# A change to a kernel

A Trainium2 kernel in raw Bass. Each change is traced through the code before it is run; then its result is given, and at the end why.

## The inputs

From the reference program:

~~~python
D_MODEL = 1024
BATCH = 1
SEQ = 1024
DEPTH = 1
N_HEADS = 8
HEAD_DIM = 64
N_KV_HEADS = 2
GROUP = N_HEADS // N_KV_HEADS
ATTN_WIDTH = N_HEADS * HEAD_DIM
KV_WIDTH = 2 * N_KV_HEADS * HEAD_DIM
N_NSA_BRANCHES = 3
CMP_BLOCK = 32
CMP_STRIDE = 16
CMP_HIDDEN = 64
SEL_BLOCK = 64
SEL_TOP_N = 16
WINDOW = 512
Q_BLOCK = 128
POOL_GROUPS = 4
POOL_GROUP_DIM = 128
POOL_WIDTH = POOL_GROUPS * POOL_GROUP_DIM
POOL_WINDOWS = (2, 4, 8, 16)
N_MIXERS = 2
D_FF = 4 * D_MODEL
IN_WIDTH = ATTN_WIDTH + N_NSA_BRANCHES * KV_WIDTH + N_NSA_BRANCHES * N_HEADS + POOL_WIDTH + N_MIXERS * D_MODEL
EPS = 1e-6
NEG = -1e30
FORCE = 1e6
kernel_name = "nsa_pool_gated_hybrid"
_drawn_inputs = setup_inputs
def setup_inputs(seed: int = 0) -> dict:
    key = jax.random.key(seed)
    ks = jax.random.split(key, 16)
    def nrm(k, shape, fan_in):
        return jax.random.normal(k, shape, jnp.float32) * (fan_in ** -0.5)
    def gain(k, shape):
        return 1.0 + 0.02 * jax.random.normal(k, shape, jnp.float32)
    return {
        "x": jax.random.normal(ks[0], (BATCH, SEQ, D_MODEL), jnp.float32),
        "norm1_g": gain(ks[1], (DEPTH, D_MODEL)),
        "w_in": nrm(ks[2], (DEPTH, D_MODEL, IN_WIDTH), D_MODEL),
        "cmp_pe": 0.02 * jax.random.normal(ks[3], (DEPTH, 2, CMP_BLOCK, HEAD_DIM), jnp.float32),
        "cmp_w1": nrm(ks[4], (DEPTH, 2, CMP_BLOCK, HEAD_DIM, CMP_HIDDEN), CMP_BLOCK * HEAD_DIM),
        "cmp_w2": nrm(ks[5], (DEPTH, 2, CMP_HIDDEN, HEAD_DIM), CMP_HIDDEN),
        "w_attn_proj": nrm(ks[6], (DEPTH, ATTN_WIDTH, D_MODEL), ATTN_WIDTH),
        "w_pool": nrm(ks[7], (DEPTH, POOL_GROUPS, POOL_GROUP_DIM, POOL_GROUP_DIM), POOL_GROUP_DIM),
        "pool_scale": gain(ks[8], (DEPTH, POOL_WIDTH)),
        "w_pool_proj": nrm(ks[9], (DEPTH, POOL_WIDTH, D_MODEL), POOL_WIDTH),
        "w_out": nrm(ks[10], (DEPTH, D_MODEL, D_MODEL), D_MODEL),
        "norm2_g": gain(ks[11], (DEPTH, D_MODEL)),
        "w_ff1": nrm(ks[12], (DEPTH, D_MODEL, D_FF), D_MODEL),
        "w_ff2": nrm(ks[13], (DEPTH, D_FF, D_MODEL), D_FF),
        "final_g": gain(ks[14], (D_MODEL,)),
    }
def setup_inputs(seed=0):
    import zlib
    import numpy as np
    out = dict(_drawn_inputs(seed))
    spreads = {}
    factors = {'norm1_g': 4.742,
     'cmp_pe': 200.0,
     'pool_scale': 18.338,
     'norm2_g': 13.312,
     'final_g': 23.653}
    for name, (base, spread) in spreads.items():
        noise = np.random.default_rng([zlib.crc32(name.encode()), seed]).standard_normal(out[name].shape)
        drawn = base * np.exp(spread * noise) if base else spread * noise
        out[name] = __import__('jax').numpy.asarray(drawn.astype(out[name].dtype))
    for name, factor in factors.items():
        out[name] = (out[name] * factor).astype(out[name].dtype)
    return out
~~~

## The kernel

This version passes the check below. Parts that the changes do not touch are left out, as marked.

~~~python
import concourse.bass as bass
from concourse import mybir
from contextlib import ExitStack
def hybrid_trunk(nc, x, norm1_g, w_in, cmp_pe, cmp_w1, cmp_w2, w_attn_proj, w_pool, pool_scale,
                 w_pool_proj, w_out, norm2_g, w_ff1, w_ff2, final_g, out):
    f32 = mybir.dt.float32
    f32r = mybir.dt.float32r
    ALU = mybir.AluOpType
    ACT = mybir.ActivationFunctionType
    P = 128
    S, D = x.shape[1], x.shape[2]
    KT = D // P
    TT = S // P
    HALF = 512
    FF = w_ff1.shape[2]
    HEADS, HD, GROUPS = 8, 64, 2
    GR = HEADS // GROUPS
    WIN_TILES = 512 // P
    NCMP, CSTRIDE, CBLOCK = 63, 16, 32
    CP = 64
    NEG = -1e30
    EPS = 1e-6
    O_GATE = HEADS * HD + 3 * 2 * GROUPS * HD
# ... lines 24 to 27 left out
    U_POOL, U_GATE, U_KC, U_VC, U_KS, U_VS, U_KW, U_VW, U_Q = 0, 4, 5, 6, 7, 8, 9, 10, 11
    N1 = 15
    NZ = N1
# ... lines 31 to 35 left out
    N_MISC = 19
# ... lines 37 to 44 left out
    with ctx:
        def sem(name):
            return ctx.enter_context(nc.semaphore(name))
        START = (nc.sbuf_base + 63) // 64 * 64
        END = nc.sbuf_usable_end
        cursor = [START]
# ... lines 51 to 55 left out
        def place(name, shape, dt=f32):
            off = cursor[0]
            cursor[0] += size_of(shape)
            assert cursor[0] <= END, (name, cursor[0] - END)
            return nc.alloc_sbuf_tensor_at(name, shape, dt, offset=off)
# ... lines 61 to 65 left out
        ident = place("ident", [P, P])
        ones = place("ones", [P, P])
        gcol = place("gcol", [P, 2 * KT + 4])
        g1, g2, psc = gcol[:, 0:KT], gcol[:, KT:2 * KT], gcol[:, 2 * KT:]
        qscale = place("qscale", [P, N1])
        ssum = place("ssum", [P, TT])
        msq = place("msq", [P, TT])
        rms = place("rms", [P, TT])
        rstd = place("rstd", [P, TT])
        gates = place("gates", [P, TT, HEADS, 3])
        cvalid = place("cvalid", [P, 1])
        mx = place("mx", [P, 2, GR, 3])
        nb = place("nb", [P, 2, GR, 3])
        esum = place("esum", [P, 2, GR, 3])
        rs = place("rs", [P, 2, GR, 3])
        ARENA = cursor[0]
        kS = place("kS", [P, GROUPS, S], f32r)
        kW = place("kW", [P, GROUPS, S], f32r)
# ... lines 84 to 90 stand in the diff
        REGION = cursor[0]
        ORDER = [7, 1, 6, 2, 5, 3, 4, 0]
        ITER = [(g, i) for g in range(GROUPS) for i in ORDER]
        NIT = len(ITER)
        def n_slc(i):
            return (i + 1) * P
        def n_win(i):
            return min(i + 1, WIN_TILES + 1) * P
        def n_row(i):
            return n_slc(i) + n_win(i) + CP
# ... lines 101 to 115 stand in the diff
        xt = place("xt", [P, TT, D])
        after_x = cursor[0]
        cw1 = place("cw1", [P, 2, CBLOCK // 2, HD])
# ... lines 119 to 125 stand in the diff
        cursor[0] = REGION
        up = place("up", [P, 4, PAD + S])
        tA = place("tA", [P, PAD + S])
        tB = place("tB", [P, PAD + S])
        icnt = place("icnt", [P, 4, PAD])
# ... lines 131 to 137 stand in the diff
        gtd = place("gtd", [NG, S])
        pe2 = place("pe2", [P, 2, CBLOCK // 2])
        cb = place("cb", [HD, 2])
        cu = place("cu", [HD, 2, P])
        cv = place("cv", [HD, P])
        cz = place("cz", [HD, P])
        kcs = place("kcs", [P, P])
        cursor[0] = ARENA
        yhi = place("yhi", [P, 4, S], f32r)
        ohi = place("ohi", [P, 4, S], f32r)
        olo = place("olo", [P, 4, S], f32r)
        ylo = place("ylo", [P, 4, S], f32r)
        RAW = cursor[0]
        xT = place("xT", [P, KT, S])
        TAIL = cursor[0]
        xr = place("xr", [P, 2, D])
        mg = place("mg", [P, 2, 2, HALF])
        mt = place("mt", [P, 2, HALF])
        ct = place("ct", [P, 2, HALF])
        cursor[0] = QUERIES - size_of([P, 2, S])
        oraw = [None, place("oraw1", [P, 2, S])]
        oraw[0] = place("oraw0", [P, 2, S])
        assert RAW <= QUERIES - size_of([P, 2, S]) and cursor[0] <= TAIL
        cursor[0] = ARENA
        h2hi = place("h2hi", [P, KT, S], f32r)
        h2lo = place("h2lo", [P, KT, S], f32r)
        assert cursor[0] == RAW
        cursor[0] = TAIL
# ... lines 166 to 171 left out
        cursor[0] = ARENA
# ... lines 173 to 179 left out
        proj = nc.dram_tensor("proj_scratch", [N1 * P, S], f32).ap()
# ... lines 181 to 192 left out
        st_proj = [sem("st_proj0"), sem("st_proj1")]
# ... lines 194 to 198 left out
        misc, misc_ev = sem("misc"), sem("misc_ev")
        k_hi, v_hi, gate_tanh = sem("k_hi"), sem("v_hi"), sem("gate_tanh")
        gelu_arg, gelu_tanh = sem("gelu_arg"), sem("gelu_tanh")
        k_ready = sem("k_ready")
        q_in = [sem("q_in0"), sem("q_in1")]
        q_hi, q_lo = sem("q_hi"), sem("q_lo")
        s_slc, s_win, m_slc, m_win = sem("s_slc"), sem("s_win"), sem("m_slc"), sem("m_win")
# ... lines 206 to 225 left out
        def proj_col(n):
            return O_POOL + P * n if n < U_GATE else O_GATE if n == U_GATE else O_GATE - 6 * P + P * (n - U_KC) if n < U_Q \
                else P * (n - U_Q)
        first_block = [0]
        for g, i in ITER:
            first_block.append(first_block[-1] + len(blocks(i)))
        BLOCK_SHARE = (0, 4, 8, 12, 16)
# ... lines 233 to 235 left out
        def chunk(it, r):
            b = blocks(ITER[it][1])
            lo, hi = [round(len(b) * c / 16) for c in BLOCK_SHARE[r:r + 2]]
            return [(first_block[it] + k, k, *b[k]) for k in range(lo, hi)]
        Z_STEPS = 2 * KT - 2
        def branch_cols(i):
            a, b = n_slc(i), n_slc(i) + n_win(i)
            return (0, a), (a, b), (b, b + CP)
# ... lines 244 to 253 left out
        def _(sp):
            def load(n, src, slot):
                sp.wait_ge(w_hi, n - 1)
                sp.wait_ge(w_lo, n - 1)
                sp.dma_start(wraw[:, slot], src).then_inc(w_raw[slot], 16)
            for lo, src in ((0, norm1_g), (KT, norm2_g), (2 * KT, pool_scale)):
                rows = src[0].rearrange("(k p) -> k p", p=P)
                sp.dma_start(grow[lo:lo + rows.shape[0]], rows).then_inc(const_in, 16)
# ... lines 262 to 271 left out
            def load_unit(n):
                if n < N1:
# ... lines 274 to 276 left out
                    load(n, w_in_u[:, :, bass.ds(O_MERGE + (q % 2) * D + (q // 2) * P, P)], n % 2)
                else:
                    load_ab(n, n % 2, n - N3)
            def load_parts(n, slot, low, high):
                sp.wait_ge(w_hi, n - 1)
                sp.wait_ge(w_lo, n - 1)
                sp.dma_start(wraw[:, slot, 0:4], low).then_inc(w_raw[slot], 16)
                sp.dma_start(wraw[:, slot, 4:8], high).then_inc(w_raw[slot], 16)
            def load_ab(n, slot, m):
                load_parts(n, slot, w_ap_u[:, :, bass.ds(P * m, P)], w_pp_u[:, :, bass.ds(P * m, P)])
            def rows(unit):
                sp.wait_ge(st_proj[unit % 2], 16 * (unit // 2 + 1))
                return proj[unit * P:(unit + 1) * P, :]
            def load_shifted(dst, unit, s):
                src = rows(unit).rearrange("(g d) t -> d g t", d=HD)
                sp.dma_start(dst[0:HD], src).then_inc(s, 16)
                sp.dma_start(dst[HD:P, :, 0:S - 1], src[:, :, 1:S]).then_inc(s, 16)
            def load_twice(dst, unit, s):
# ... lines 295 to 300 stand in the diff
                sp.wait_ge(ev[0], n + 1)
                sp.wait_ge(ev[1], n + 1)
                sp.dma_start(proj[n * P:(n + 1) * P, :], stage[:, n % 2]).then_inc(st_proj[n % 2], 16)
                if n == U_GATE:
                    for unit in range(4):
                        src = rows(unit)
                    sp.wait_ge(pad_ready, 1)
                    sp.dma_start(up[:, :, PAD:], proj[0:4 * P, :].rearrange("(k p) t -> p k t", p=P)).then_inc(u_in, 16)
                    sp.dma_start(wp[:], w_pool[0].rearrange("g c d -> c g d")).then_inc(pool_w_in, 16)
                if n == U_KC:
                    sp.dma_start(gtd[:], rows(U_GATE)[0:NG]).then_inc(gate_in, 16)
                if n == U_VC:
                    load_shifted(ldA, U_KC, kc_in)
                if n == U_KS:
                    load_shifted(ldB, U_VC, vc_in)
                if n == 9:
                    sp.wait_ge(misc, 3)
                    sp.dma_start(ldA[:, 0], rows(U_VS)).then_inc(vs_in, 16)
                if n == 10:
                    sp.wait_ge(misc, 5)
                    load_twice(ldB, U_KS, ks_in)
                if n == 11:
                    sp.dma_start(ldA[:, 1], rows(U_VW)).then_inc(vw_in, 16)
# ... lines 324 to 338 stand in the diff
            def store_o(it):
                g, i = ITER[it]
                sp.wait_ge(o_ready, it + 1)
                dst = oscr[g * GR * HD:(g + 1) * GR * HD, i * P:(i + 1) * P].rearrange("(r d) t -> d r t", d=HD)
# ... lines 343 to 351 stand in the diff
                if 1 <= it <= Z_STEPS:
                    store_z(it, 1)
                if it >= 1:
                    store_o(it - 1)
                if it + 2 < NIT:
                    load_q(it + 2)
                if it < Z_STEPS:
                    load_unit(NZ + it + 4)
                    store_z(it + 1, 0)
            def load_o(g):
                for s in range(2):
                    sp.wait_ge(st_o[s], 16 * (NIT // GROUPS // 2) * (g + 1))
                sp.dma_start(oraw[g][:], oscr[g * 2 * P:(g + 1) * 2 * P, :].rearrange("(k p) t -> p k t", p=P)).then_inc(o_in[g], 16)
            zscr_m = zscr.rearrange("(m z p) t -> m p z t", z=2, p=P)
            def load_gates(m, peeled):
                for h in range(2):
                    if not peeled:
# ... lines 369 to 371 left out
            def load_x(t, peeled, slot):
                if not peeled:
                    sp.wait_ge(xr_t, t - 1)
                sp.dma_start(xr[:, slot], x[0, bass.ds(P * t, P), :]).then_inc(xr_in[slot], 16)
            sp.wait_ge(s_win, GR * NIT)
# ... lines 377 to 420 left out
        def _(pool):
# ... lines 422 to 431 left out
            for j in range(4):
                for side in range(2):
                    last = pool.memset(qscale[side * HD:(side + 1) * HD, U_Q + j:U_Q + j + 1],
                                       2.0 ** (2 * j + side + 1) * HD ** -0.5)
            last.then_inc(consts, 1)
            def h_low(t):
                pool.wait_ge(h_hi, t + 1)
                nc.gpsimd.tensor_tensor(alo[:, :, t * P:(t + 1) * P], hraw[:, t % 2],
                                        ahi[:, :, t * P:(t + 1) * P].bitcast(f32), ALU.subtract).then_inc(h_lo, 1)
# ... lines 441 to 446 left out
            link(pool.iota(TC[:], pattern=[[-P, TT], [CSTRIDE, CP]], base=CBLOCK - 1, channel_multiplier=-1,
# ... lines 448 to 452 left out
            link(pool.affine_select(out=TC[:], in_=TC[:], compare_op=ALU.is_ge, fill=NEG, base=-(CBLOCK - 1),
                                    pattern=[[P, TT], [-CSTRIDE, CP]], channel_multiplier=1))
            link(pool.affine_select(out=TW[:, 0:P], in_=TW[:, 0:P], compare_op=ALU.is_gt, fill=NEG, base=0,
                                    pattern=[[1, P]], channel_multiplier=-1))
            link(pool.memset(TC[:, :, NCMP:CP], NEG))
# ... lines 458 to 468 left out
            pool.memset(chid[:, :, :, NCMP:CP], 0.0).then_inc(consts, 1)
# ... lines 470 to 483 left out
        def _(act):
            def split_hi(n, slot, raw_count, first=False):
                act.wait_ge(w_raw[slot], raw_count)
                if not first:
                    act.wait_ge(u_done, 2 * (n - 1))
                nc.scalar.activation(whi[:, slot], wraw[:, slot], ACT.Copy).then_inc(w_hi, 1)
# ... lines 490 to 492 left out
            def h_high(t):
                act.wait_ge(hraw_ready, t + 1)
                nc.scalar.activation(ahi[:, :, t * P:(t + 1) * P], hraw[:, t % 2], ACT.Copy).then_inc(h_hi, 1)
# ... lines 496 to 509 left out
            def evac_proj(n, slot, col, reuse=None):
                act.wait_ge(u_done, 2 * n + 1)
                if reuse is not None:
                    act.wait_ge(st_proj[slot], reuse)
                nc.scalar.activation(stage[:, slot, 0:HALF], psU[:, 2 * slot], ACT.Copy, scale=qscale[:, col]).then_inc(ev[0], 1)
            act.wait_ge(consts, 1)
            act.wait_ge(h_lo, TT)
            step = [0]
            def wait_misc(s):
                assert s == step[0] + 1, (s, step)
                step[0] = s
                act.wait_ge(misc, s)
            def gelu_tanh_of(b):
                act.wait_ge(gelu_arg, b + 1)
                nc.scalar.activation(cz[:, 0:GROUPS * NCMP], cv[:, 0:GROUPS * NCMP], ACT.Tanh, scale=GELU_C).then_inc(gelu_tanh, 1)
            def value_hi(s, vt, q):
                act.wait_ge(misc, s)
                ps = psX[:, (s - 1) % 4].rearrange("p (t g d) -> p t g d", t=4, g=GROUPS)
                nc.scalar.activation(vt[:, 4 * q:4 * q + 4, :, 0:HD], ps, ACT.Copy).then_inc(v_hi, 1)
# ... lines 529 to 536 stand in the diff
                if n == 9:
                    gelu_tanh_of(1)
                if n == 11:
                    value_hi(15, vS, 0)
                    value_hi(16, vS, 1)
                    key_hi(kS, ldB, ks_in)
                if n == 12:
                    act.wait_ge(misc, 17)
                    nc.scalar.activation(gate_t[:], psX[:, 16 % 4, 0:TT * NG], ACT.Tanh, scale=0.5).then_inc(gate_tanh, 1)
                    value_hi(18, vW, 0)
# ... lines 547 to 557 stand in the diff
                if k == 0:
                    act.wait_ge(nb_ready, it * GR + r + 1)
                nc.scalar.activation(PB[it % 2][:, r, lo:hi], PB[it % 2][:, r, lo:hi], ACT.Exp,
                                     scale=2.0 ** -(g * GR + r + 1), bias=nb[:, it % 2, r, k:k + 1],
                                     accum_out=esum[:, it % 2, r, k:k + 1]).then_inc(exp_done, 1)
            def prob_hi(B, kind):
                rows = CP if kind == "cmp" else P
                act.wait_ge(t_done, B + 1)
                if B >= 2:
                    act.wait_ge(pv_done, B - 1)
                nc.scalar.activation(pth[0:rows, B % 2], psX[0:rows, B % 2], ACT.Copy).then_inc(pt_hi, 1)
            def out_half(it):
                act.wait_ge(pv_done, first_block[it + 1])
                if it >= 1:
                    act.wait_ge(o_ready, it)
                nc.scalar.activation(otmp[:], psX[HD:P, 2], ACT.Copy).then_inc(o_half, 1)
            def gate_hi(q, h):
                act.wait_ge(u_done, 2 * (NZ + q) + h + 1)
                if q:
# ... lines 577 to 589 stand in the diff
                        gate_hi(it, 1)
                    if r == 0 and it < Z_STEPS:
                        split_hi(NZ + it + 2, (NZ + it) % 2, raw_need(NZ + it + 2))
                    if r == 2 and it < Z_STEPS:
                        gate_hi(it + 1, 0)
                    if r == 2 and it + 2 < NIT:
                        query_hi(it + 2)
                    todo = chunk(it, r)
                    for k in range(max(len(todo), 3)):
                        if k < len(todo):
                            prob_hi(todo[k][0], todo[k][2])
                        if k < 3 and it + 1 < NIT:
                            exponentials(it + 1, r, k)
                out_half(it)
            def part_hi(dst, src):
                nc.scalar.activation(dst, src, ACT.Copy).then_inc(yo_hi, 1)
            split_hi(N3, N3 % 2, raw_need(N3))
            for h in range(2):
                part_hi(yhi[:, :, h * HALF:(h + 1) * HALF], yraw[:, :, h * HALF:(h + 1) * HALF])
            gate_hi(2 * KT - 1, 0)
# ... lines 610 to 614 left out
            gate_hi(2 * KT - 1, 1)
            act.wait_ge(yo_lo, 5)
            def mixed(n, slot, m, t_slot, need, tile):
                split_hi(n + 1, (slot + 1) % 2, need)
                act.wait_ge(xr_t, m + 1)
                nc.scalar.activation(xT[:, 0:4, bass.ds(P * m, P)],
                                     psX[:, 2 * t_slot].rearrange("p (k t) -> p k t", k=4), ACT.Copy).then_inc(xT_a, 1)
                for h in range(2):
                    act.wait_ge(c_sum, 2 * m + h + 1)
                    nc.scalar.activation(ahi[:, bass.ds(m, 1), h * HALF:(h + 1) * HALF], ct[:, h:h + 1], ACT.Copy,
# ... lines 625 to 629 left out
            def out_evac(m):
                for h in range(2):
                    act.wait_ge(res[h], m + 1)
                    nc.scalar.activation(h2hi[:, bass.ds(m, 1), h * HALF:(h + 1) * HALF], xT[:, bass.ds(m, 1), h * HALF:(h + 1) * HALF],
                                         ACT.Copy, scale=g2[:, bass.ds(m, 1)]).then_inc(h2_hi, 1)
# ... lines 635 to 639 left out
            def up_evac(n, u, s, t):
# ... lines 641 to 643 left out
                for h in range(2):
                    act.wait_ge(rsq_ready, s + h + 1)
                    nc.scalar.activation(ahi[:, bass.ds(t, 1), h * HALF:(h + 1) * HALF], rsq[:, h:h + 1], ACT.Copy).then_inc(hid_hi, 1)
# ... lines 647 to 676 left out
        def _(dve):
# ... lines 678 to 682 left out
            def split_lo(n, slot):
                dve.wait_ge(w_hi, n + 1)
                nc.vector.tensor_tensor(wlo[:, slot], wraw[:, slot], whi[:, slot].bitcast(f32), ALU.subtract).then_inc(w_lo, 1)
# ... lines 686 to 714 left out
            def evac_proj(n, slot, col, reuse=None):
                dve.wait_ge(u_done, 2 * n + 2)
                if reuse is not None:
                    dve.wait_ge(st_proj[slot], reuse)
                nc.vector.tensor_scalar(stage[:, slot, HALF:], psU[:, 2 * slot + 1], qscale[:, col], None, ALU.mult).then_inc(ev[1], 1)
# ... lines 720 to 725 left out
            def pool_mix(k):
# ... lines 727 to 734 left out
                nc.vector.tensor_tensor(up[:, k, PAD:], dst[:, PAD:], up[:, k, PAD:], ALU.subtract).then_inc(pooled, 1)
                dve.wait_ge(pooled, k + 1)
            def take_y(s):
                k, h = s // 2, s % 2
                ps = wait_misc()
                nc.vector.tensor_scalar(yraw[:, k, h * HALF:(h + 1) * HALF], ps, psc[:, k:k + 1], None,
                                        ALU.mult).then_inc(misc_ev, 1)
            def value_lo(vt, q, count):
                ps = wait_misc().rearrange("p (t g d) -> p t g d", t=4, g=GROUPS)
                dve.wait_ge(v_hi, count)
                nc.vector.tensor_tensor(vt[:, 4 * q:4 * q + 4, :, HD:], ps, vt[:, 4 * q:4 * q + 4, :, 0:HD].bitcast(f32),
                                        ALU.subtract).then_inc(misc_ev, 1)
            def key_lo(b, dst, src):
                dve.wait_ge(k_hi, b + 1)
                nc.vector.tensor_tensor(dst[HD:P], src[HD:P], dst[HD:P].bitcast(f32), ALU.subtract).then_inc(k_ready, 1)
            n2 = GROUPS * NCMP
            def hidden(b):
                ps = wait_misc()
                link(nc.vector.tensor_scalar(cu[:, b, 0:n2], ps[0:HD, 0:n2], cb[:, b:b + 1], None, ALU.add))
                link(nc.vector.tensor_tensor(cv[:, 0:n2], cu[:, b, 0:n2], cu[:, b, 0:n2], ALU.mult))
                link(nc.vector.tensor_scalar(cv[:, 0:n2], cv[:, 0:n2], 0.044715, 1.0, ALU.mult, ALU.add))
                nc.vector.tensor_tensor(cv[:, 0:n2], cv[:, 0:n2], cu[:, b, 0:n2], ALU.mult).then_inc(gelu_arg, 1)
                dve.wait_ge(gelu_tanh, b + 1)
                nc.vector.scalar_tensor_tensor(out=chid[:, b, :, 0:NCMP], in0=cz[:, 0:n2].rearrange("p (g c) -> p g c", g=GROUPS),
                                               scalar=1.0, in1=cu[:, b, 0:n2].rearrange("p (g c) -> p g c", g=GROUPS),
                                               op0=ALU.add, op1=ALU.mult).then_inc(misc_ev, 1)
            def compressed(b):
                ps = wait_misc()[:, 0:P]
                if b == 0:
                    link(nc.vector.tensor_scalar(kcs[:], ps, 0.5, None, ALU.mult))
                    link(nc.vector.tensor_copy(kC[:].rearrange("p g c -> p (g c)"), kcs[:]))
                    nc.vector.tensor_tensor(kC[HD:P].rearrange("p g c -> p (g c)"), kcs[HD:P],
                                            kC[HD:P].rearrange("p g c -> p (g c)").bitcast(f32), ALU.subtract).then_inc(misc_ev, 1)
                else:
                    link(nc.vector.tensor_scalar(kcs[0:CP], ps[0:CP], 0.5, None, ALU.mult))
# ... lines 770 to 777 stand in the diff
                    nc.vector.reciprocal(icnt[:], icnt[:]).then_inc(icnt_ready, 1)
                    dve.wait_ge(icnt_ready, 1)
                if n == 5:
                    dve.wait_ge(u_in, 16)
                    pool_mix(0)
                    pool_mix(1)
                if n == 6:
                    ps = wait_misc()
                    nc.vector.tensor_copy(pe2[:].rearrange("p b j -> p (b j)"), ps[:, 0:CBLOCK]).then_inc(misc_ev, 1)
                    pool_mix(2)
                if n == 7:
                    ps = wait_misc()
                    nc.vector.tensor_copy(cb[:], ps[0:HD, 0:2]).then_inc(misc_ev, 1)
                    pool_mix(3)
                if n == 8:
                    dve.wait_ge(consts, 2)
                    hidden(0)
                if n == 9:
                    compressed(0)
                    hidden(1)
                if n == 10:
                    compressed(1)
                    for s in range(4):
                        take_y(s)
                if n == 11:
                    for s in range(4, 8):
                        take_y(s)
                    value_lo(vS, 0, 1)
                    value_lo(vS, 1, 2)
                    key_lo(0, kS, ldB)
                if n == 12:
                    wait_misc()
                    dve.wait_ge(gate_tanh, 1)
                    link(nc.vector.tensor_scalar(gates[:].rearrange("p t h b -> p (t h b)"), gate_t[:], 1.0, 0.5, ALU.add, ALU.mult))
                    nc.vector.tensor_scalar(gates[:, 0, :, 0:1], gates[:, 0, :, 0:1], cvalid[:, 0:1], None, ALU.mult).then_inc(misc_ev, 1)
                    value_lo(vW, 0, 3)
# ... lines 814 to 828 stand in the diff
                nc.vector.tensor_tensor_reduce(out=row[:, r, 0:a], in0=psS0[:, 0:a], in1=T1[:, S - a:S], scale=1.0, scalar=-3e38,
                                               op0=ALU.add, op1=ALU.max, accum_out=mx[:, it % 2, r, 0:1]).then_inc(m_slc, 1)
                dve.wait_ge(s_win, e + 1)
                nc.vector.tensor_tensor_reduce(out=row[:, r, a:b], in0=psS1[:, 0:b - a], in1=TW[:, (WIN_TILES + 1) * P - (b - a):],
                                               scale=1.0, scalar=-3e38, op0=ALU.add, op1=ALU.max, accum_out=mx[:, it % 2, r, 1:2])
                nc.vector.tensor_tensor_reduce(out=row[:, r, b:b + CP], in0=psS1[:, b - a:b - a + CP], in1=TC[:, i], scale=1.0,
                                               scalar=-3e38, op0=ALU.add, op1=ALU.max, accum_out=mx[:, it % 2, r, 2:3]).then_inc(m_win, 1)
                dve.wait_ge(m_win, e + 1)
                nc.vector.tensor_scalar(nb[:, it % 2, r], mx[:, it % 2, r], -2.0 ** -(head + 1), None, ALU.mult).then_inc(nb_ready, 1)
            def weights(it, r):
                g, i = ITER[it]
                head = g * GR + r
                w = rs[:, it % 2, r]
                row = PB[it % 2]
                dve.wait_ge(exp_done, 3 * (it * GR + r + 1))
                link(nc.vector.reciprocal(w, esum[:, it % 2, r]))
                nc.vector.tensor_tensor(w[:, 0:2], gates[:, i, head, 1:3], w[:, 0:2], ALU.mult)
                link(nc.vector.tensor_tensor(w[:, 2:3], gates[:, i, head, 0:1], w[:, 2:3], ALU.mult))
                for k, (lo, hi) in enumerate(branch_cols(i)):
                    last = nc.vector.tensor_scalar(row[:, r, lo:hi], row[:, r, lo:hi], w[:, k:k + 1], None, ALU.mult)
                last.then_inc(p_ready, 1)
            def prob_lo(B, kind):
                rows = CP if kind == "cmp" else P
                dve.wait_ge(pt_hi, B + 1)
                nc.vector.tensor_tensor(ptl[0:rows, B % 2], psX[0:rows, B % 2], pth[0:rows, B % 2].bitcast(f32),
                                        ALU.subtract).then_inc(pt_lo, 1)
            def out_sum(it):
                dve.wait_ge(o_half, it + 1)
                if it >= 2:
# ... lines 858 to 865 stand in the diff
                    weights(0, r - 1)
            weights(0, GR - 1)
            for it in range(NIT):
                for r in range(GR):
                    if it + 1 < NIT:
                        maxima(it + 1, r)
                    if r == 1 and it < Z_STEPS:
                        split_lo(NZ + it + 2, (NZ + it) % 2)
                    if r == 0 and it:
                        out_sum(it - 1)
                    if r == 2 and it + 2 < NIT:
                        query_lo(it + 2)
                    todo = chunk(it, r)
                    own = min(len(todo), 3) if r == GR - 1 else None
                    for k in range(len(todo) + 1):
                        if k == W_POS and r and it + 1 < NIT or k == len(todo) < W_POS and r and it + 1 < NIT:
                            weights(it + 1, r - 1)
# ... lines 883 to 887 left out
            def part_lo(dst, src, hi, count):
                dve.wait_ge(yo_hi, count)
                nc.vector.tensor_tensor(dst, src, hi.bitcast(f32), ALU.subtract).then_inc(yo_lo, 1)
# ... lines 891 to 900 left out
            def mix(n, slot, m, t_slot, need):
                split_lo(n + 1, (slot + 1) % 2)
# ... lines 903 to 915 left out
                for h in range(2):
                    cols = slice(h * HALF, (h + 1) * HALF)
                    dve.wait_ge(c_hi, 2 * m + h + 1)
                    nc.vector.scalar_tensor_tensor(out=alo[:, bass.ds(m, 1), cols], in0=ct[:, h:h + 1], scalar=0.5,
                                                   in1=ahi[:, bass.ds(m, 1), cols].bitcast(f32), op0=ALU.mult,
                                                   op1=ALU.subtract).then_inc(c_lo, 1)
# ... lines 922 to 928 left out
            def out_evac(n, u, m, s):
# ... lines 930 to 934 left out
                for h in range(2):
                    cols = slice(h * HALF, (h + 1) * HALF)
                    dve.wait_ge(h2_hi, s + h + 1)
                    nc.vector.scalar_tensor_tensor(out=h2lo[:, bass.ds(m, 1), cols], in0=xT[:, bass.ds(m, 1), cols],
                                                   scalar=g2[:, bass.ds(m, 1)], in1=h2hi[:, bass.ds(m, 1), cols].bitcast(f32),
                                                   op0=ALU.mult, op1=ALU.subtract).then_inc(h2_lo, 1)
# ... lines 941 to 945 left out
            def up_evac(s, c, t):
# ... lines 947 to 949 left out
                for h in range(2):
                    dve.wait_ge(hid_hi, s + h + 1)
                    nc.vector.tensor_tensor(alo[:, bass.ds(t, 1), h * HALF:(h + 1) * HALF], rsq[:, h:h + 1],
                                            ahi[:, bass.ds(t, 1), h * HALF:(h + 1) * HALF].bitcast(f32), ALU.subtract).then_inc(hid_lo, 1)
# ... lines 954 to 1006 left out
        def _(pe):
            def three(ps, slot, k, w, hi, lo, cols, start, stop):
                nc.tensor.matmul(ps, whi[:, slot, w], hi[:, k, cols], start=start, stop=False)
                nc.tensor.matmul(ps, whi[:, slot, w], lo[:, k, cols], start=False, stop=False)
                return nc.tensor.matmul(ps, wlo[:, slot, w], hi[:, k, cols], start=False, stop=stop)
            def unit(n, slot, hi, lo, bank, before=None):
                pe.wait_ge(w_lo, n + 1)
                for h in range(2):
                    for k in range(KT):
                        if before:
                            before(h, k)
                        last = three(psU[:, bank + h], slot, k, k, hi, lo, slice(h * HALF, (h + 1) * HALF), k == 0, k == KT - 1)
# ... lines 1019 to 1039 left out
            def bank():
                if step[0] >= 4:
                    pe.wait_ge(misc_ev, step[0] - 3)
# ... lines 1043 to 1050 left out
            def encodings_hidden():
                pe.wait_ge(misc_ev, 1)
# ... lines 1053 to 1057 left out
            def hidden(br, src, s):
                pe.wait_ge(s, 32)
                b = bank()
                for j in range(J):
                    rhs = src[:, :, 2 * j:2 * j + CSTRIDE * (NCMP - 1) + 1:CSTRIDE]
                    last = nc.tensor.matmul(b[0:HD, 0:GROUPS * NCMP], cw1[:, br, j], rhs, start=(j == 0), stop=(j == J - 1))
                last.then_inc(misc, 1)
            def compressed(br):
                pe.wait_ge(misc_ev, step[0])
                b = bank()
                if br == 0:
                    last = nc.tensor.matmul(b[:, 0:GROUPS * CP], cw2[:, 0], chid[:, 0].rearrange("p g c -> p (g c)"), start=True, stop=True)
                else:
                    for g in range(GROUPS):
                        last = nc.tensor.matmul(b[0:CP, g * HD:(g + 1) * HD], chid[:, 1, g], cw2[:, 1, 0:HD], start=True, stop=True)
# ... lines 1073 to 1077 left out
            def value_turn(src, s, q):
# ... lines 1079 to 1081 left out
                for t in range(4):
                    last = nc.tensor.transpose(b[:, t * P:(t + 1) * P], src[:, (4 * q + t) * P:(4 * q + t + 1) * P], ident[:])
# ... lines 1084 to 1090 left out
            for n in range(N1):
                unit(n, n % 2, ahi, alo, 2 * (n % 2), proj_before(n, n))
# ... lines 1093 to 1101 left out
                if n == 10:
                    compressed(1)
                    assert step[0] == N_CMP
# ... lines 1105 to 1107 left out
                if n == 11:
                    for s in range(4, 8):
                        pool_product(s // 2, s % 2)
                    assert step[0] == N_Y
# ... lines 1112 to 1117 left out
            assert step[0] == N_MISC, step[0]
            def scores(it, r):
                g, i = ITER[it]
                e = it * GR + r
                s = it % 2
                if r == 0:
                    pe.wait_ge(q_lo, it + 1)
# ... lines 1125 to 1127 left out
                for c in range(0, a, HALF):
                    n = min(HALF, a - c)
                    nc.tensor.matmul(psS0[:, c:c + n], qh[:, s, r], kS[:, g, c:c + n], start=True, stop=False)
                    last = nc.tensor.matmul(psS0[:, c:c + n], ql[:, s, r], kS[:, g, c:c + n], start=False, stop=True)
# ... lines 1132 to 1134 left out
                for c in range(0, w, HALF):
                    n = min(HALF, w - c)
                    ks = kW[:, g, a - w + c:a - w + c + n]
                    nc.tensor.matmul(psS1[:, c:c + n], qh[:, s, r], ks, start=True, stop=False)
                    nc.tensor.matmul(psS1[:, c:c + n], ql[:, s, r], ks, start=False, stop=True)
                nc.tensor.matmul(psS1[:, w:w + CP], qh[:, s, r], kC[:, g], start=True, stop=False)
                nc.tensor.matmul(psS1[:, w:w + CP], ql[:, s, r], kC[:, g], start=False, stop=True).then_inc(s_win, 1)
            def turn(it, B, kind, kb):
                g, i = ITER[it]
                if B >= 2:
                    pe.wait_ge(pt_lo, B - 1)
                width = CP if kind == "cmp" else P
                col = prob_col(i, kind, kb)
                for r in range(GR):
                    last = nc.tensor.transpose(psX[0:width, B % 2, r * P:(r + 1) * P], PB[it % 2][:, r, col:col + width], ident[:])
                last.then_inc(t_done, 1)
            def values(it, B, kind, kb):
                g, i = ITER[it]
                first, final = B == first_block[it], B == first_block[it + 1] - 1
                if first and it >= 1:
                    pe.wait_ge(o_ready, it)
                pe.wait_ge(pt_lo, B + 1)
                v = {"slc": vS[:, kb, g], "win": vW[:, kb, g], "cmp": vC[:, g]}[kind]
                rows = CP if kind == "cmp" else P
                nc.tensor.matmul(psX[:, 2], v, pth[0:rows, B % 2], start=first, stop=False)
                nc.tensor.matmul(psX[:, 2], v, ptl[0:rows, B % 2], start=False, stop=final).then_inc(pv_done, 1)
            def gates(q, lo, hi):
                n, slot = NZ + q, (NZ + q) % 2
                for h, k in [divmod(c, KT) for c in range(lo, hi)]:
                    if h == 0 and k == 0:
                        pe.wait_ge(w_lo, n + 1)
                    if k == 0 and (q or h):
                        pe.wait_ge(z_ready, 2 * q + h)
                    last = three(psX[:, 3], slot, k, k, ahi, alo, slice(h * HALF, (h + 1) * HALF), k == 0, k == KT - 1)
# ... lines 1169 to 1180 stand in the diff
                    if it + 1 < NIT:
                        scores(it + 1, r)
                    todo = chunk(it, r)
                    g0, g1 = GATE_SHARE[r:r + 2]
                    lead = (GATE_LEAD if r == 0 else 0) if todo else g1 - g0
                    share = [g0 + lead + (g1 - g0 - lead) * k // max(1, 2 * len(todo)) for k in range(2 * len(todo) + 1)]
                    if it < Z_STEPS:
                        gates(it + 1, g0, g0 + lead)
                    if r == 0:
                        pe.wait_ge(p_ready, GR * (it + 1))
                    for k, (B, _k, kind, kb) in enumerate(todo):
                        turn(it, B, kind, kb)
                        if it < Z_STEPS:
                            gates(it + 1, share[2 * k], share[2 * k + 1])
                        if pending:
                            values(*pending.pop())
                        pending.append((it, B, kind, kb))
                        if it < Z_STEPS:
                            gates(it + 1, share[2 * k + 1], share[2 * k + 2])
                if pending:
                    values(*pending.pop())
            gates(2 * KT - 1, 0, 2 * KT)
            pe.wait_ge(m_slc, GR * NIT)
            pe.wait_ge(m_win, GR * NIT)
            def mixers(n, slot, m, t_slot, peeled):
# ... lines 1206 to 1217 left out
                def pool_part(h):
                    for k in range(4):
                        three(psU[:, 2 * h + 1], slot, k, 4 + k, yhi, ylo, slice(h * HALF, (h + 1) * HALF), k == 0, k == 3)
                def attention_part(h):
                    for k in range(4):
                        if peeled == 0 and k % 2 == 0:
                            pe.wait_ge(yo_lo, 3 if k == 0 else 4 + h)
                        last = three(psU[:, 2 * h], slot, k, k, ohi, olo, slice(h * HALF, (h + 1) * HALF), k == 0, k == 3)
# ... lines 1226 to 1251 left out
            for u in range(2):
                unit(N4 + u, (N4 + u) % 2, ahi, alo, 2 * u, out_before(u, True))
            with pe.Fori(1, KT // 2) as j:
                for u in range(2):
                    unit(N4 + u + 2 * j, (N4 + u) % 2, ahi, alo, 2 * u, out_before(2 * j + u, False))
# ... lines 1257 to 1278 left out
            def mlp_round(r, first_round=False):
                for which, before, hi, lo in ((0, up_before, h2hi, h2lo), (1, down_before, ahi, alo)):
                    n = N5 + KT * which
                    for u in range(2):
                        unit(n + u + 2 * KT * r, (n + u) % 2, hi, lo, 2 * u, before(r, u, True))
                    if first_round and which == 0:
                        norm2_sums()
                    with pe.Fori(1, KT // 2) as j:
                        for u in range(2):
                            unit(n + u + 2 * j + 2 * KT * r, (n + u) % 2, hi, lo, 2 * u, before(r, 2 * j + u, False))
# ... lines 1289 to 1303 left out
def kernel(**inputs):
# ... lines 1305 to 1310 left out
    for name in _INS:
        a = _np.ascontiguousarray(inputs[name])
        arrays[f"in_{name}_dram"] = a
        args.append(nc.dram_tensor(f"in_{name}_dram", a.shape, _mybir.dt.from_np(a.dtype), kind="ExternalInput").ap())
    for i, (shape, dtype) in enumerate(_OUTS):
        dt = _mybir.dt.from_np(_np.dtype(dtype))
        args.append(nc.dram_tensor(f"out_{i}_dram", shape, dt, kind="ExternalOutput").ap())
# ... lines 1318 to 1321 left out
~~~

## The check

Each version is built for the chip and then run in the instruction-level simulator with its race detector on. The run must end, and the outputs must be finite and agree with the reference within bounds. A version can fail by a data race, a semaphore race, a deadlock, NaN or inf, wrong values, a read of memory that it has not written, or a refusal by the build. The simulator fills memory that was never written with NaN and refuses most reads of bytes that still belong to an earlier tile.

## Change 1, to the kernel above

~~~diff
--- before.py
+++ after.py
@@ -84,7 +84,6 @@
         kC = place("kC", [P, GROUPS, CP], f32r)
         vS = place("vS", [P, TT, GROUPS, 2 * HD], f32r)
         vW = place("vW", [P, TT, GROUPS, 2 * HD], f32r)
-        vC = place("vC", [CP, GROUPS, 2 * HD], f32r)
         T1 = place("T1", [P, S])
         TW = place("TW", [P, (WIN_TILES + 1) * P])
         TC = place("TC", [P, TT, CP])
@@ -101,15 +100,18 @@
         def blocks(i):
             return [("slc", kb) for kb in range(i + 1)] + \
                    [("win", kb) for kb in range(i + 1 - n_win(i) // P, i + 1)] + [("cmp", 0)]
-        PB = [place("prob0", [P, GR, n_row(7)]), place("prob1", [P, GR, n_row(3)])]
+        PB = [place("prob0", [P, GR, n_row(7)])]
+        ostg = place("ostg", [HD, 2, GR * P])
+        vC = place("vC", [CP, GROUPS, 2 * HD], f32r)
         QUERIES = cursor[0]
         qraw = place("qraw", [P, 2, GR, P])
         qh = place("qh", [P, 2, GR, P], f32r)
         ql = place("ql", [P, 2, GR, P], f32r)
+        STAGE = cursor[0]
+        PB.append(place("prob1", [P, GR, n_row(3)]))
         pth = place("pth", [P, 2, GR * P], f32r)
         ptl = place("ptl", [P, 2, GR * P], f32r)
         otmp = place("otmp", [HD, GR * P])
-        ostg = place("ostg", [HD, 2, GR * P])
         zst = place("zst", [P, 2, HALF])
         yraw = place("yraw", [P, 4, S])
         cursor[0] = REGION
@@ -119,7 +121,8 @@
         cw2 = place("cw2", [HD, 2, 2 * HD])
         pet = place("pet", [CBLOCK // 2, 2, 2 * HD])
         chid = place("chid", [HD, 2, GROUPS, CP])
-        after_c = cursor[0]
+        assert after_x == QUERIES and cursor[0] <= STAGE
+        cursor[0] = STAGE
         hraw = place("hraw", [P, 2, KT, P])
         sqj = place("sqj", [P, D])
         grow = place("grow", [2 * KT + 4, P])
@@ -131,7 +134,7 @@
         wp = place("wp", [P, 4, P])
         gate_t = place("gate_t", [P, TT * NG])
         assert cursor[0] <= after_x
-        cursor[0] = after_c
+        cursor[0] = STAGE
         stage = place("stage", [P, 2, S])
         ldA = place("ldA", [P, GROUPS, S])
         ldB = place("ldB", [P, GROUPS, S])
@@ -295,6 +298,14 @@
                 src = rows(unit).rearrange("(g d) t -> d g t", d=HD)
                 for side in range(2):
                     sp.dma_start(dst[side * HD:(side + 1) * HD], src).then_inc(s, 16)
+            def load_q(it):
+                g, i = ITER[it]
+                if it >= 2:
+                    sp.wait_ge(q_lo, it - 1)
+                src = proj[U_Q * P + g * GR * HD:U_Q * P + (g + 1) * GR * HD, i * P:(i + 1) * P]
+                for side in range(2):
+                    sp.dma_start(qraw[side * HD:(side + 1) * HD, it % 2], src.rearrange("(r d) t -> d r t", d=HD)) \
+                        .then_inc(q_in[it % 2], 16)
             load_unit(2)
             load_unit(3)
             for n in range(N1):
@@ -324,15 +335,12 @@
                 if n == 13:
                     sp.wait_ge(misc, N_MISC)
                     load_twice(ldA, U_KW, kw_in)
+                    for unit in (U_Q, U_Q + 1):
+                        src = rows(unit)
+                    sp.wait_ge(misc_ev, N_MISC)
+                    load_q(0)
+                    load_q(1)
                 load_unit(n + 4)
-            def load_q(it):
-                g, i = ITER[it]
-                if it >= 2:
-                    sp.wait_ge(q_lo, it - 1)
-                src = proj[U_Q * P + g * GR * HD:U_Q * P + (g + 1) * GR * HD, i * P:(i + 1) * P]
-                for side in range(2):
-                    sp.dma_start(qraw[side * HD:(side + 1) * HD, it % 2], src.rearrange("(r d) t -> d r t", d=HD)) \
-                        .then_inc(q_in[it % 2], 16)
             def store_z(q, h):
                 sp.wait_ge(z_ready, 2 * q + h + 1)
                 sp.dma_start(zscr[q * P:(q + 1) * P, h * HALF:(h + 1) * HALF], zst[:, h]).then_inc(st_z[h], 16)
@@ -343,9 +351,6 @@
                 sp.dma_start(dst, ostg[:, it % 2].rearrange("d (r t) -> d r t", r=GR)).then_inc(st_o[it % 2], 16)
             for s in range(2):
                 sp.wait_ge(st_proj[s], 16 * ((N1 + 1 - s) // 2))
-            sp.wait_ge(k_ready, 2)
-            load_q(0)
-            load_q(1)
             store_z(0, 0)
             store_z(0, 1)
             for it in range(NIT):
@@ -529,8 +534,16 @@
             def key_hi(dst, src, s):
                 act.wait_ge(s, 32)
                 nc.scalar.activation(dst[:], src[:], ACT.Copy).then_inc(k_hi, 1)
+            def query_hi(it):
+                act.wait_ge(q_in[it % 2], 32 * (it // 2 + 1))
+                if it >= 2:
+                    act.wait_ge(s_win, GR * (it - 1))
+                nc.scalar.activation(qh[:, it % 2], qraw[:, it % 2], ACT.Copy).then_inc(q_hi, 1)
             for n in range(N1):
                 split_hi(n + 1, (n + 1) % 2, raw_need(n + 1), first=(n == 0))
+                if n == N1 - 1:
+                    query_hi(0)
+                    query_hi(1)
                 evac_proj(n, n % 2, slice(n, n + 1), 16 * (n // 2) if n >= 2 else None)
                 if n == 8:
                     gelu_tanh_of(0)
@@ -547,11 +560,6 @@
                     value_hi(19, vW, 1)
                 if n == 13:
                     key_hi(kW, ldA, kw_in)
-            def query_hi(it):
-                act.wait_ge(q_in[it % 2], 32 * (it // 2 + 1))
-                if it >= 2:
-                    act.wait_ge(s_win, GR * (it - 1))
-                nc.scalar.activation(qh[:, it % 2], qraw[:, it % 2], ACT.Copy).then_inc(q_hi, 1)
             def exponentials(it, r, k):
                 g, i = ITER[it]
                 lo, hi = branch_cols(i)[k]
@@ -577,13 +585,12 @@
                     act.wait_ge(st_z[h], 16 * q)
                 nc.scalar.activation(zst[:, h], psX[:, 3], ACT.Tanh, scale=0.5).then_inc(z_ready, 1)
             split_hi(NZ + 1, (NZ + 1) % 2, raw_need(NZ + 1))
-            gate_hi(0, 0)
-            query_hi(0)
-            query_hi(1)
-            gate_hi(0, 1)
             for r in range(GR):
                 for k in range(3):
                     exponentials(0, r, k)
+                if r == 0:
+                    gate_hi(0, 0)
+            gate_hi(0, 1)
             for it in range(NIT):
                 for r in range(GR):
                     if r == 0 and 1 <= it <= Z_STEPS:
@@ -770,8 +777,14 @@
                     kv = kcs[0:CP].rearrange("c (g d) -> c g d", g=GROUPS)
                     link(nc.vector.tensor_copy(vC[:, :, 0:HD], kv))
                     nc.vector.tensor_tensor(vC[:, :, HD:], kv, vC[:, :, 0:HD].bitcast(f32), ALU.subtract).then_inc(misc_ev, 1)
+            def query_lo(it):
+                dve.wait_ge(q_hi, it + 1)
+                nc.vector.tensor_tensor(ql[:, it % 2], qraw[:, it % 2], qh[:, it % 2].bitcast(f32), ALU.subtract).then_inc(q_lo, 1)
             for n in range(N1):
                 split_lo(n + 1, (n + 1) % 2)
+                if n == N1 - 1:
+                    query_lo(0)
+                    query_lo(1)
                 evac_proj(n, n % 2, slice(n, n + 1), 16 * (n // 2) if n >= 2 else None)
                 if n == 0:
                     dve.wait_ge(pad_ready, 1)
@@ -814,15 +827,15 @@
                     value_lo(vW, 1, 4)
                 if n == 13:
                     key_lo(1, kW, ldA)
-            def query_lo(it):
-                dve.wait_ge(q_hi, it + 1)
-                nc.vector.tensor_tensor(ql[:, it % 2], qraw[:, it % 2], qh[:, it % 2].bitcast(f32), ALU.subtract).then_inc(q_lo, 1)
             def maxima(it, r):
                 g, i = ITER[it]
                 e = it * GR + r
                 head = g * GR + r
                 row = PB[it % 2]
                 a, b = n_slc(i), n_slc(i) + n_win(i)
+                if it == 1 and r == 0:
+                    for slot in range(2):
+                        dve.wait_ge(st_proj[slot], 16 * ((N1 + 1 - slot) // 2))
                 if it >= 2 and r == 0:
                     dve.wait_ge(t_done, first_block[it - 1])
                 dve.wait_ge(s_slc, e + 1)
@@ -858,8 +871,6 @@
                     dve.wait_ge(st_o[it % 2], 16 * (it // 2))
                 nc.vector.tensor_tensor(ostg[:, it % 2], psX[0:HD, 2], otmp[:], ALU.add).then_inc(o_ready, 1)
             split_lo(NZ + 1, (NZ + 1) % 2)
-            query_lo(0)
-            query_lo(1)
             for r in range(GR):
                 maxima(0, r)
                 if r:
@@ -1169,12 +1180,13 @@
                     if k == KT - 1:
                         last.then_inc(u_done, 1)
             pe.wait_ge(misc_ev, N_MISC)
-            gates(0, 0, 2 * KT)
+            gates(0, 0, 2)
             pe.wait_ge(ev[0], N1)
             pe.wait_ge(ev[1], N1)
             pe.wait_ge(k_ready, 2)
-            for r in range(GR):
+            for r, (lo, hi) in enumerate(((2, 6), (6, 10), (10, 13), (13, 2 * KT))):
                 scores(0, r)
+                gates(0, lo, hi)
             pending = []
             for it in range(NIT):
                 for r in range(GR):
~~~

### Trace

1. The hunks in order.
 - Layout: `vC` leaves the arena and joins `PB[0]` and `ostg` below `QUERIES`. `PB[1]`, `pth`, `ptl`, `otmp`, `zst`, `yraw` start at or after `STAGE`.
 - Layout: the staging overlays start at `STAGE` instead of `after_c`, with a new assert.
 - SP: `load_q` is defined earlier; `load_q(0)`, `load_q(1)` run at n == 13 behind `rows(11)`, `rows(12)` and `misc_ev`. The later pair and `k_ready` wait go.
 - ACT: `query_hi(0/1)` move to n == 14; `gate_hi(0,0)` follows the first head's exponentials, `gate_hi(0,1)` follows all.
 - DVE: `query_lo(0/1)` move to n == 14; `maxima(1,0)` waits for `st_proj`.
 - PE: unit 15's gate product is cut as 0-2-6-10-13-16 around `scores(0,r)`, in `psX[:,3]`.

2. Sizes per partition. PB0 is 4·1728·4 = 27648, `ostg` 4096, `vC` 1024: 32768 in all. `xt` is 8·1024·4 = 32768, so `after_x == QUERIES` holds. `qraw`, `qh`, `ql` are 4096 each, so STAGE = QUERIES+12288. `cw1` 8192, `cw2` 1024, `pet` 1024, `chid` 1024 total 11264, within it. From ARENA, REGION is 8192+8192+512+8192+8192+4096+2560+2048 = 41984, QUERIES 74752, STAGE 87040. Before, REGION was 43008 and `after_c` 43008+32768+11264 = 87040. The staging buffers have not moved at all.

3. `yraw` starts at 87040+17408+4096+4096+2048+4096 = 118784, as before (43008+75776). Staging ends with `kcs`: 8192·3+4096+128+64+1024+512·3 = 31424, so 118464, taking `cb` as 64. `take_y` therefore writes `yraw` clear of live staging. The peak is unchanged.

4. Assert on `oraw`: RAW is 65536; QUERIES-8192 = 66560, and the cursor ends at 82944, below TAIL 98304. It holds.

5. Does `vC` (73728..74752) survive from n == 10? `up`, `tA`, `tB`, `icnt`, `wp`, `gate_t` end at REGION+28032, below vC's REGION+31744. PB0 and `ostg` end exactly where it begins. `xt` covers it, but `ahi`/`alo` must be complete before ACT's unit loop runs (`act.wait_ge(h_lo, TT)`), and `compressed(1)` follows a misc product. `oraw1` covers it later; see step 9.

6. `qraw`, `qh`, `ql` now lie over `cw1`, `cw2`, `pet`, `chid`. Could a load overtake a PE read of `cw1`? SP first waits `misc` 19 and `misc_ev` 19, which follow every misc product. For `ql` over `cw2`/`pet`/`chid`, DVE has itself passed misc step 19 at n == 12. For `qh`, ACT waits `q_in`, issued behind those same waits. Ordered.

7. Source rows. `load_q(0)` and `load_q(1)` are group 0: rows 1408..1663, units 11 and 12. `rows(11)` waits `st_proj[1]` ≥ 96, `rows(12)` waits `st_proj[0]` ≥ 112. Could unit 13's in-flight store meet the 96? The Trainium skill (DMA page) warns that two DMAs in flight on one semaphore can fill each other's count. Here ACT and DVE `evac_proj(13)` waited `st_proj[1]` ≥ 16·6 = 96 before filling the slot, and SP waited `ev` ≥ 14 before storing unit 13. The count was already complete. Slot 0 has nothing beyond unit 12 issued. Group 1 loads begin at `load_q(8)`, after SP's full `st_proj` waits.

8. Does n == 13/14 deadlock? SP has passed `ev[1]` ≥ 14, an increment behind DVE's n == 12 misc work, so `misc_ev` 19 is already met. SP issues both `load_q` before `load_unit(17)`, which needs `w_hi` ≥ 16 from ACT's `split_hi(15)`; that precedes `query_hi(0)`. `query_hi(0)` needs `q_in[0]` 32, issued. `query_lo(0)` needs `q_hi` 1. Then both evacuate unit 14, and SP stores it. No cycle. `load_q(2)` waits `q_lo` ≥ 1, so `qraw` slot 0 is free; `q_in[0]` goes 32 then 64 with the first wait long past.

9. `oraw1` at 66560..74752 now lies over PB0's tail, `ostg` and `vC`. Could the load precede their last use? `load_o(1)` waits both `st_o` ≥ 16·4·2 = 128, that is all 16 stores. Store 15 needs `o_ready` 16, whose `out_sum(15)` waits `o_half` 16, which waits the last `pv_done`. That covers `vC`, PB0 and the DMA read of `ostg`. `oraw0` lies over `qraw`/`qh` exactly as before, with SP's `s_win` ≥ 64 printed ahead of the later phase.

10. PB1 (87040..104448) lies over `stage`, `ldA` and 1024 bytes of `ldB`. First write is `maxima(1,0)`, behind `st_proj` 128 and 112: even units number 8, odd 7, so both are final totals. `ldA`'s last readers are `key_hi(kW)`, waited by DVE as `k_hi` 2, and DVE's own `key_lo`; the PE transposes are covered by misc 19. `ldB` likewise through `k_hi` 1. `pth`/`ptl`/`otmp` over `ldB`/`gtd` are first written after `t_done` or `pt_hi`, behind PE's `k_ready` 2 and `misc_ev` 19. The removed SP `k_ready` wait guarded old `qh` and `ql` over `ldA`; new `qh` and `ql` are outside it. PB1 stays adequate: odd iterations use i = 1, 2, 3, 0.

11. `ostg` partly covers `gate_t` (REGION+27264..28032). DVE reads `gate_t` at n == 12 and writes `ostg` only after `o_half`. Fine.

12. Prologue of PE. `gates(0,0,2)` waits `w_lo` 16 and writes only bank `psX[:,3]`, free after `misc_ev` 19. `scores(0,0)` then has `ev` 15, `k_ready` 2 and `q_lo` 1. Indices 2..5 run, `scores(0,1)`, then 6..9: index 7 gives `u_done` 31, index 8 waits `z_ready` 1. ACT must reach `gate_hi(0,0)` first: it needs three exponentials of head 0, hence `nb_ready` 1, hence `s_slc`/`s_win` 1, already issued. Then `u_done` 31, met. No cycle.

13. Continuing: `weights(0,0)` needs `exp_done` 3, before the gate. `weights(0,1)` comes after `maxima(0,2)`, whose scores follow index 9. ACT passes `gate_hi(0,0)` independently. The last chunk 13..15 gives `u_done` 32 without needing a later ACT result; `gate_hi(0,1)` then gives `z_ready` 2, awaited by `gates(1)`. All 16 indices are covered once. Scores between the pieces use other banks, so by the Trainium skill (PSUM page) their start flag does not clear bank 3's written bits.

14. Weight slot 1 is read by unit 15 for longer. `split_hi(17)` waits `u_done` 2·16 = 32, so it cannot overwrite it. `split_hi(16)` uses slot 0 and waits 30. SP's `store_z(0,*)` before `load_q(2)` waits `z_ready` 2, which needs only `q` 0 and units already loaded.

15. Tail overlays: `xr` (98304..106496) now covers PB1's end and `pth[0]`; before it covered `ql`, `pth`, `ptl[0]`. `mg` covers `pth[1]`, `ptl`, `otmp`; before `ptl[1]`, `otmp`, `ostg`. The first loads' waits are in lines left out. The old overlays needed the closing PV products for `xr`, and `otmp`'s last read for `mg`. PE issues `turn` of the last block before `values` of the last two, and matmuls complete in order, so such waits also free PB1. For `xT`, ACT waits `yo_lo` 5, and DVE's `split_lo(N3 + 1)` waits for the `w_hi` of ACT's `split_hi(N3 + 1)`, issued behind that wait, so both halves of `oraw` are consumed.

16. Weighing: no fault is found in layout, counts or order. The riskiest new access is `maxima(1,0)` writing PB1 over `stage`, closed by `dve.wait_ge(st_proj[slot], ...)` at 128 and 112; next is `load_o(1)` over `ostg` and `vC`, closed by `st_o` ≥ 128. The remaining doubt is the unseen tail waits. The forecast is a pass.

Verdict before the run: it passes the check (chance of passing: 87 in 100).

### Result

The version passed the check.

## Why change 1 passed

A near version failed with a data race:

~~~text
RaceCondition: Single-core race (core 0)
WRITE(prob1_82) without proper synchronization with prior op READ(stage_102) that updates st_proj0 to 128, but this WRITE only waited on st_proj0 >= 112. The prior op is SDMA packets on HWDGE queue of SP (qSPDynamicHW) engines 0,1,2,3,4,5,6,7,8,9,10,11,12,13,14,15 (#64 on engine 0).
Prior Instruction I-281 :  SP DMACopy wait:S[ev1]>=15 out=[dt.float32@proj_scratch_set+1835008:[[1024, 128], [1, 1024]]] in=[dt.float32@stage_102_set:[[2048, 128], [1, 1024]]] queue=qSPDynamicHW mode=Copy oob_is_err=True cce_op=AluOpType.bypass single_packet=False ant_dge_precooked=True  update:S[st_proj0]+=16
[cut]
~~~

From that version to this one:

~~~diff
--- before.py
+++ after.py
@@ -834,4 +834,7 @@
                 row = PB[it % 2]
                 a, b = n_slc(i), n_slc(i) + n_win(i)
+                if it == 1 and r == 0:
+                    for slot in range(2):
+                        dve.wait_ge(st_proj[slot], 16 * ((N1 + 1 - slot) // 2))
                 if it >= 2 and r == 0:
                     dve.wait_ge(t_done, first_block[it - 1])
~~~

The riskiest move puts `prob1` at `STAGE`, wholly over `stage` and `ldA`. SP's store of unit 14 may still be reading `stage` when DVE first writes `prob1` in `maxima(1, 0)`. The added `dve.wait_ge(st_proj[slot], 16 * ((N1 + 1 - slot) // 2))` demands 128 on slot 0 and 112 on slot 1, the totals for 8 even and 7 odd units.

The near version lacks only these lines. Its message names I-281, which waits `ev1>=15` and writes at offset 1835008 = 14·128·1024, so it is unit 14. The write to `prob1` was covered only to `st_proj0 >= 112`. DVE itself waits for that value in `evac_proj` at n == 14 (`16 * (n // 2)`), and the early `load_q(0)`, behind `rows(U_Q + 1)`, carries no more than 112 either.

In the earlier kernel `prob1` (70656 to 88064) already overlapped the first 1024 bytes of `stage`. There the full `st_proj` waits stood before `load_q(0)`, so the query chain carried 128. Moving the queries early removed that cover. The deciding rule comes from the message and from the Trainium skill's DMA page: a DMA's full completion count shows that it is done, and a lower count does not.

On a chip. No chip run of this version is shown, and a pass in the simulator leaves that open.

The trace in hindsight. The forecast was right. Step 10 decided it: `prob1` over `stage`, closed at 128 and 112. Steps 3 and 5 use sizes whose constants are left out (`size_of`, `PAD`, `NG`). Step 15 rests on left-out waits for `xr` and `mg`, and the pass settles that doubt for the simulator only. Step 10 did not say what had guarded the old 1024-byte overlap, but that does not alter its finding.

To carry over. When a DMA-fed load is moved ahead of a full completion wait, list every later write that relied on that wait through the load's chain, and check that an overlay of the stored buffer still waits for the last store's full count on each slot.
